# A change to a kernel

A Trainium2 kernel in Tile for eight cores. Each change is traced through the code before it is run; then its result is given, and at the end why.

## The inputs

From the reference program:

~~~python
D_MODEL = 1024
BATCH = 1
SEQ = 512
DEPTH = 1
DEC_BATCH = 1
DEC_SEQ = 512
PAST_LEN = 128
GRID_W = 64
QBLK = 128
D_PLE = 256
EPS = 1e-6
H_A = 4
DH_A = 64
W_A = H_A * 2 * DH_A
H_B = 8
KV_B = 2
REP_B = H_B // KV_B
DH_B = 64
W_B = H_B * DH_B
ROPE_THETA = 10000.0
H_C = 8
DH_C = 64
W_C = H_C * DH_C
NA_ROWS = 8
NA_COLS = 16
T5_BUCKETS = 32
T5_MAX_DIST = 128
IN_SIZES = (
    2 * H_A * DH_A, 2 * H_A * DH_A, W_A, W_A,
    W_B, KV_B * DH_B, KV_B * DH_B, W_B,
    W_C, W_C, W_C, W_C,
    3 * D_MODEL,
)
IN_W = sum(IN_SIZES)
kernel_name = "hybrid_diff_gqa_natten_encoder"
_drawn_inputs = setup_float32
def setup_float32(seed: int = 0) -> dict:
    key = jax.random.key(0)
    ks = jax.random.split(key, 20)
    f32 = jnp.float32
    def nrm(k, shape, scale):
        return jax.random.normal(k, shape, f32) * scale
    return {
        "x_prompt": nrm(ks[0], (BATCH, SEQ, D_MODEL), 1.0),
        "x_sample": nrm(ks[1], (DEC_BATCH, DEC_SEQ, D_MODEL), 1.0),
        "p_prompt": nrm(ks[2], (DEPTH, BATCH, SEQ, D_PLE), 1.0),
        "p_sample": nrm(ks[3], (DEPTH, DEC_BATCH, DEC_SEQ, D_PLE), 1.0),
        "t5_table": nrm(ks[4], (T5_BUCKETS, 2 * H_A), 0.2),
        "pre_norm_g": 1.0 + nrm(ks[5], (DEPTH, D_MODEL), 0.1),
        "w_in": nrm(ks[6], (DEPTH, D_MODEL, IN_W), D_MODEL ** -0.5),
        "lambda_qk": nrm(ks[7], (DEPTH, 4, DH_A), 0.1),
        "subln_g": 1.0 + nrm(ks[8], (DEPTH, 2 * DH_A), 0.1),
        "q_norm_g": 1.0 + nrm(ks[9], (DEPTH, DH_B), 0.1),
        "k_norm_g": 1.0 + nrm(ks[10], (DEPTH, DH_B), 0.1),
        "na_rpb": nrm(ks[11], (DEPTH, H_C, 2 * NA_ROWS - 1, 2 * NA_COLS - 1), 0.2),
        "w_branch_a": nrm(ks[12], (DEPTH, W_A, D_MODEL), W_A ** -0.5),
        "w_branch_b": nrm(ks[13], (DEPTH, W_B, D_MODEL), W_B ** -0.5),
        "w_branch_c": nrm(ks[14], (DEPTH, W_C, D_MODEL), W_C ** -0.5),
        "w_out": nrm(ks[15], (DEPTH, D_MODEL, D_MODEL), D_MODEL ** -0.5),
        "post_norm_g": 1.0 + nrm(ks[16], (DEPTH, D_MODEL), 0.1),
        "w_ple_proj": nrm(ks[17], (DEPTH, D_PLE, D_MODEL), D_PLE ** -0.5),
        "w_ple_gate": nrm(ks[18], (DEPTH, D_MODEL, D_MODEL), D_MODEL ** -0.5),
    }
def setup_float32(seed=0):
    import zlib
    import numpy as np
    out = dict(_drawn_inputs(seed))
    spreads = {}
    factors = {'q_norm_g': 8.0, 'k_norm_g': 8.0, 'na_rpb': 3.795}
    for name, (base, spread) in spreads.items():
        noise = np.random.default_rng([zlib.crc32(name.encode()), seed]).standard_normal(out[name].shape)
        drawn = base * np.exp(spread * noise) if base else spread * noise
        out[name] = __import__('jax').numpy.asarray(drawn.astype(out[name].dtype))
    for name, factor in factors.items():
        out[name] = (out[name] * factor).astype(out[name].dtype)
    return out
def setup_inputs():
    return {k: jnp.asarray(v).astype(jnp.bfloat16) for k, v in setup_float32(0).items()}
~~~

## The kernel

This version passes the check below. Parts that the changes do not touch are left out, as marked.

~~~python
import math
import contextlib
import numpy as np
import concourse.bass as bass
from concourse import mybir
from concourse.kernels.custom_comms.operand import DstId, remote_transfer
from concourse.libnrt import PhysicalAddress, get_dma_mask_from_physical, logical_to_physical_core_id
BF = mybir.dt.bfloat16
F32 = mybir.dt.float32
ACTF = mybir.ActivationFunctionType
ALU = mybir.AluOpType
AX = mybir.AxisListType
GROUPS = [list(range(8))]
ENGINES = {
    mybir.EngineType.SP, mybir.EngineType.Pool, mybir.EngineType.PE, mybir.EngineType.DVE, mybir.EngineType.Activation,
}
EPS = 1e-6
NEG = -1e30
def input_shard_spec():
    return {}
def _t5_onehot():
    rel = np.arange(-511, 512)
# ... lines 23 to 34 left out
def _rope():
    t = np.arange(512)
    row, col = (t // 64).astype(np.float32), (t % 64).astype(np.float32)
    inv = np.float32(10000.0) ** (-np.arange(16, dtype=np.float32) / np.float32(16))
    ang = np.stack([row[:, None] * inv, col[:, None] * inv], axis=1)
    ang = np.stack([ang, ang], axis=2)
    cos, sin = np.cos(ang), np.sin(ang).copy()
    sin[:, :, 0, :] *= -1.0
    return cos.reshape(512, 64), sin.reshape(512, 64)
LINES = 8
def _route_to_rank0(arm):
    rank = arm.logical % 8
    node = arm.node_id_4 & 1
    first = arm.logical - rank
    target = logical_to_physical_core_id(first, node, trn_type="TRN2")
    legal = get_dma_mask_from_physical(arm.pa.phys, target)
    use = [e for e in range(16) if legal >> e & 1][-LINES:]
    assert len(use) == LINES and target // 8 == arm.pa.phys // 8
    return rank, PhysicalAddress.from_phys(target), sum(1 << e for e in use)
def _np_bf16(a):
    return np.asarray(a).astype(mybir.dt.np(BF))
def kernel(tc, ins, outs):
# ... lines 57 to 75 left out
    scr_a = nc.dram_tensor("scr_a", [2, 1024], BF)
    scr_c = nc.dram_tensor("scr_c", [2, 576], BF)
# ... lines 78 to 83 left out
    ):
        warm = cp.tile([128, 1], F32, name="warm")
        nc.vector.memset(warm[:], 0.0)
        nc.scalar.activation(warm[:], warm[:], ACTF.Exp)
        ident = cp.tile([128, 128], BF, name="ident")
        nc.scalar.dma_start(out=ident[:], in_=ident_d[:, :])
        xt = cp.tile([128, 4, 1024], BF, name="xt", tag="s0")
        x_parts = [slice(0, 1), slice(1, 2), slice(2, 4)]
        x_loads = [[], []]
        for r in x_parts:
            for loads, src, cond in zip(x_loads, (xp, xs), (s == 0, s != 0)):
                loads.append(
                    nc.sync.dma_start(
                        out=xt[:, r, :],
# ... lines 98 to 102 left out
        def reads_x(ins, rb):
            for loads in x_loads:
                tc.add_manual_dep(
                    ins, loads[min(rb, 2)].name,
                    mybir.DependencyInfo(mybir.DependencyClass.Sync, mybir.DependencyReason.DATA),
                )
        t5t = cp.tile([32, 2], BF, name="t5t")
        oh = cp.tile([32, 1024], BF, name="oh", tag="thg")
        preg = cp.tile([128, 8], BF, name="preg")
        gq = cp.tile([128, 4, 64], BF, name="gq")
        rope = cp.tile([128, 2, 4, 64], F32, name="rope", tag="mT")
        cmask = cp.tile([128, 3, 32], BF, name="cmask")
        lam_in = cp.tile([128, 4, 64], BF, name="lam_in")
        sgc = cp.tile([128, 1], BF, name="sgc")
        fb = cp.tile([128, 2, 8, 32], BF, name="fb")
        fbm = cp.tile([128, 3, 2, 8, 32], BF, name="fbm")
        v = cp.tile([128, 4, 3, 66], BF, name="v")
        vC = cp.tile([128, 5, 2, 66], BF, name="vC")
        vT = cp.tile([128, 5, 8, 16], BF, name="vT")
        ckT = cp.tile([128, 8, 80], BF, name="ckT")
        identf = cp.tile([128, 128], F32, name="identf")
        nhalf = cp.tile([128, 16], F32, name="nhalf")
        preg32 = cp.tile([128, 8], F32, name="preg32")
        prow = cp.tile([8, 128], BF, name="prow", tag="x1T")
        tz = cp.tile([128, 2, 896], BF, name="tz")
        relb = cp.tile([2, 1024], BF, name="relb", tag="xon")
        tcols = [j * 128, 512 + j * 128, 3328 + j * 128, 3840 + j * 128, 1536 + j * 128, 2816 + j * 128, 4864 + j * 128, 4352 + j * 128]
        wTall = cp.tile([128, 8, 8, 128], BF, name="wTall", tag="s1")
        wT = [wTall[:, i] for i in range(8)]
        wV = cp.tile([128, 8, 384], BF, name="wV", tag="s2")
        xo = cp.tile([128, 1024], BF, name="xo")
        po = cp.tile([128, 256], BF, name="po")
        def wslice(col, n):
            return w_in[0, :, bass.ds(col, n)].rearrange("(k p) n -> p k n", p=128)
        def ldT(i):
            nc.sync.dma_start(out=wT[i], in_=wslice(tcols[i], 128))
        def rsqrt(out, in_, n):
            nc.gpsimd.tensor_tensor(out=out, in0=in_, in1=nhalf[:, 0:n], op=ALU.pow)
        ssq = cp.tile([128, 8], F32, name="ssq")
        rx = cp.tile([128, 8], F32, name="rx")
        hT = cp.tile([128, 8, 512], BF, name="hT", tag="s3")
        def row_factor(src, i, eng):
            junk = wk.tile([128, 1024], BF, name="junk")
            if eng:
                r = nc.scalar.activation(junk[:], src, ACTF.Square, accum_out=ssq[:, i:i + 1])
            else:
                r = nc.vector.tensor_tensor_reduce(
                    out=junk[:], in0=src, in1=src, scale=1.0, scalar=0.0, op0=ALU.mult, op1=ALU.add,
                    accum_out=ssq[:, i:i + 1],
                )
            if i < 4:
                reads_x(r.ins, i)
        def rsqrt_rows(a, b):
            nc.vector.tensor_scalar(
                out=ssq[:, a:b], in0=ssq[:, a:b], scalar1=1.0 / 1024, scalar2=EPS, op0=ALU.mult, op1=ALU.add
            )
            rsqrt(rx[:, a:b], ssq[:, a:b], b - a)
        flip = [0]
        def evac(out, in_):
            flip[0] ^= 1
            if flip[0]:
                nc.scalar.copy(out=out, in_=in_)
            else:
                nc.vector.tensor_copy(out=out, in_=in_)
        def x_half(rb, kg):
            tp = ps.tile([128, 4, 128], BF, name="tp0", tag=["tp", "S", "o", "pj"][rb], bufs=2)
            for k in range(4):
                t = nc.tensor.transpose(tp[:, k, :], xt[:, rb, (kg * 4 + k) * 128:(kg * 4 + k + 1) * 128], ident[:])
                reads_x(t.ins, rb)
            return tp
        def x_out(rb, kg, tp, act):
            rows = slice(rb * 128, (rb + 1) * 128)
            if act:
                for k in range(4 * kg, 4 * kg + 4):
                    nc.scalar.activation(hT[:, k, rows], tp[:, k - 4 * kg, :], ACTF.Copy, scale=preg32[:, k:k + 1])
            else:
                nc.vector.tensor_tensor(
                    out=hT[:, kg * 4:kg * 4 + 4, rows], in0=tp[:],
                    in1=preg[:, kg * 4:kg * 4 + 4].unsqueeze(2).to_broadcast([128, 4, 128]), op=ALU.mult,
                )
        RB = cp.tile([128, 512], F32, name="RB", tag="x1T")
        bqk = cp.tile([128, 4, 192], F32, name="bqk", tag="x1")
        bk, bq = bqk[:, :, 0:64], bqk[:, :, 64:192]
        def token_proj(rb, part):
            p = ps.tile([128, 512], F32, name="pj", bufs=2)
# ... lines 188 to 200 left out
        def projT(i):
            p = ps.tile([128, 512], F32, name="pj", bufs=2)
            for k in range(8):
                nc.tensor.matmul(p[:], lhsT=wT[i][:, k, :], rhs=hT[:, k, :], start=(k == 0), stop=(k == 7))
            return p
        def proj_halves(i, then):
            p = ps.tile([128, 512], F32, name="pj", bufs=2)
            for k in range(8):
                nc.tensor.matmul(p[:], lhsT=wT[i][:, k, :], rhs=hT[:, k, :], start=(k == 0), stop=(k == 7))
                if k == 3:
                    yield
            then(p)
            yield
        def evac_qk(p, scale, name, rev=0):
            t = cp.tile([128, 512], BF, name=name)
            o, a, r = t[:], p[:], RB[:]
            if rev:
                o, a, r = (z.rearrange("p (a b) -> p a b", b=rev) for z in (o, a, r))
                o = o[:, :, ::-1]
            nc.vector.scalar_tensor_tensor(out=o, in0=a, scalar=scale, in1=r, op0=ALU.mult, op1=ALU.mult)
            return t
        def evac_cq(p):
            t = cp.tile([128, 512], BF, name="cqT")
            o = t[:].rearrange("p (q r i) -> p r q i", q=4, r=8)[:, ::-1, :, ::-1]
            a, r = (z[:].rearrange("p (r q i) -> p r q i", q=4, r=8) for z in (p, RB))
            for qb in range(4):
                nc.vector.scalar_tensor_tensor(
                    out=o[:, :, qb], in0=a[:, :, qb], scalar=0.125, in1=r[:, :, qb], op0=ALU.mult, op1=ALU.mult
                )
            return t
        def evac_ck(p):
            a, r = (z[:].rearrange("p (r c) -> p r c", r=8) for z in (p, RB))
            nc.vector.tensor_tensor(out=ckT[:, :, 8:72], in0=a, in1=r, op=ALU.mult)
            return ckT
        def evac_cv(p):
            a, r = (z[:].rearrange("p (r c) -> p r c", r=8) for z in (p, RB))
            for g in range(5):
                m = slice(8 if g == 0 else 0, 8 if g == 4 else 16)
                c = slice(16 * g - 8 + m.start, 16 * g - 8 + m.stop)
                nc.vector.tensor_tensor(out=vT[:, g, :, m], in0=a[:, :, c], in1=r[:, :, c], op=ALU.mult)
        def cv_turn():
            tp = ps.tile([128, 5, 128], BF, name="tp", bufs=2)
            for g in range(5):
                nc.tensor.transpose(tp[:, g, :], vT[:, g].rearrange("p r m -> p (r m)"), ident[:])
            nc.vector.tensor_copy(out=vC[:, :, :, 0:64], in_=tp[:].rearrange("p g (h d) -> p g h d", h=2))
        ysend = [cp.tile([128, 512], BF, name=f"ysend{b}") for b in range(3)]
        yrecv = [cp.tile([128, 8, 64], BF, name=f"yrecv{b}") for b in range(3)]
        gT = [None] * 3
        def gate(b, p):
            gx = wk.tile([128, 512], BF, name="gx")
            nc.vector.tensor_tensor(out=gx[:], in0=p[:], in1=RB[:], op=ALU.mult)
            th = wk.tile([128, 512], BF, name="th")
            nc.scalar.activation(th[:], gx[:], ACTF.Tanh, scale=0.5)
            g = cp.tile([128, 512], BF, name=f"gT{b}")
            nc.vector.scalar_tensor_tensor(out=g[:], in0=th[:], scalar=1.0, in1=gx[:], op0=ALU.add, op1=ALU.mult)
            if b == 0:
                nc.vector.tensor_scalar(out=g[:], in0=g[:], scalar1=sg4[:], scalar2=None, op0=ALU.mult)
            gT[b] = g
        with tc.manual_schedule(engines=ENGINES):
            zeros = wk.tile([128, 512], BF, name="junk2")
            nc.vector.memset(zeros[:], 0.0)
            def keep_busy(n):
                idle = ps.tile([128, 512], F32, name="idle", tag="o", bufs=2)
                for _ in range(n):
                    nc.tensor.matmul(idle[:], lhsT=zeros[:, 0:128], rhs=zeros[:], start=True, stop=True)
# ... lines 266 to 295 left out
            tp = ps.tile([128, 8], BF, name="tp0", tag="pj", bufs=2)
# ... lines 297 to 316 left out
            tabq = cp.tile([128, 2, 4, 64], F32, name="tabq", tag="wpe")
            tabk = cp.tile([128, 2, 4, 64], F32, name="tabk")
# ... lines 319 to 326 left out
            sqk = cp.tile([128, 4, 3], F32, name="sqk")
            rqk = cp.tile([128, 4, 3], F32, name="rqk")
            sq = cp.tile([128, 4, 192], F32, name="sq", tag="pe")
            k32 = cp.tile([128, 4, 64], F32, name="k32", tag="rpk")
            k2 = cp.tile([128, 4, 64], F32, name="k2", tag="rp2")
            q32 = cp.tile([128, 4, 2, 64], F32, name="q32", tag="wg5")
            q2 = cp.tile([128, 4, 2, 64], F32, name="q2", tag="wg4")
            kn = cp.tile([128, 4, 2, 64], BF, name="kn")
            qn = cp.tile([128, 4, 2, 2, 64], BF, name="qn", tag="yo0")
            def halves_of(ap, heads):
                return ap.rearrange("p (g h f) -> p g h f", h=2, f=16) if heads == 1 else ap.rearrange(
                    "p e (g h f) -> p e g h f", h=2, f=16
                )
            def swap_k(rb):
                xv, tv, sv = (halves_of(z, 1) for z in (bk[:, rb], k2[:, rb], tabk[:, 1, rb]))
                for hh in range(2):
                    nc.gpsimd.tensor_tensor(out=tv[:, :, hh, :], in0=xv[:, :, 1 - hh, :], in1=sv[:, :, hh, :], op=ALU.mult)
            def swap_q(rb):
                xv, tv = (halves_of(z, 2) for z in (bq[:, rb].rearrange("p (e d) -> p e d", e=2), q2[:, rb]))
                sv = halves_of(tabq[:, 1, rb], 1)
                for hh in range(2):
                    nc.vector.tensor_tensor(
                        out=tv[:, :, :, hh, :], in0=xv[:, :, :, 1 - hh, :],
                        in1=sv[:, :, hh, :].unsqueeze(1).to_broadcast([128, 2, 2, 16]), op=ALU.mult,
                    )
# ... lines 352 to 377 left out
            rps = ps.tile([128, 512], F32, name="o", tag="o", bufs=2)
# ... lines 379 to 384 left out
            relp = [ps.tile([2, 512], F32, name="S", bufs=2) for _ in range(2)]
# ... lines 386 to 393 left out
            pk = []
            akT_steps = proj_halves(1, pk.append)
            next(akT_steps)
            def tok2T(src, name, act=True):
                tp = ps.tile([128, 4, 128], BF, name="tp", bufs=2)
                for rb in range(4):
                    nc.tensor.transpose(tp[:, rb, :], src(rb), ident[:])
                t = cp.tile([128, 512], BF, name=name)
                if act:
                    nc.scalar.copy(out=t[:], in_=tp[:].rearrange("p a d -> p (a d)"))
                else:
                    nc.vector.tensor_copy(out=t[:], in_=tp[:].rearrange("p a d -> p (a d)"))
                return t
# ... lines 407 to 412 left out
        wg = [cp.tile([128, 8, 512], BF, name=f"wg{c}", tag="s0" if c == 0 else f"wg{c}") for c in range(6)]
        wb = cp.tile([128, 12, 1024], BF, name="wb")
        with tc.manual_schedule(engines={mybir.EngineType.SP, mybir.EngineType.Pool}):
# ... lines 416 to 433 left out
            def load(out, in_):
                big.append(nc.sync.dma_start(out=out, in_=in_).ins)
                if len(big) > 2:
                    tc.add_manual_dep(
                        big[-1], big[-3].name,
                        mybir.DependencyInfo(mybir.DependencyClass.Sync, mybir.DependencyReason.DATA),
                    )
# ... lines 441 to 447 left out
            lprod = cp.tile([128, 2, 64], F32, name="lprod")
            lamv = lam_in[:].rearrange("p (a b) d -> p a b d", a=2)
            nc.gpsimd.tensor_tensor(out=lprod[:], in0=lamv[:, :, 0, :], in1=lamv[:, :, 1, :], op=ALU.mult)
            lsum = cp.tile([128, 2], F32, name="lsum")
            nc.vector.reduce_sum(out=lsum[:], in_=lprod[:], axis=AX.X)
            lexp = cp.tile([128, 2], F32, name="lexp")
            nc.scalar.activation(lexp[:], lsum[:], ACTF.Exp)
            nlam = cp.tile([128, 1], F32, name="nlam")
# ... lines 456 to 458 left out
            sg4 = cp.tile([128, 1], F32, name="sg4")
            nc.vector.tensor_scalar(out=sg4[:], in0=sgc[:], scalar1=0.4, scalar2=None, op0=ALU.mult)
            at = {}
            def softmax(S, bias_ap, total=None, scale=1.0, window=False):
                nmx = wk.tile([128, 1], F32, name="nmx", bufs=6)
                P = wk.tile([128, 512], BF, name="P", bufs=6)
                if window:
                    t = wk.tile([128, 512], F32, name="t", tag="t", bufs=3)
# ... lines 467 to 474 left out
                elif bias_ap is not None:
                    t = wk.tile([128, 512], F32, name="t", tag="t", bufs=3)
# ... lines 477 to 486 left out
            def transposed(P, tag="tp", n=4):
                tp = ps.tile([128, 4, 128], BF, name="tp", tag=tag, bufs=2)
                for kb in range(n):
                    at["turn"] = nc.tensor.transpose(tp[:, kb, :], P[:, kb * 128:(kb + 1) * 128], ident[:])
                PT = wk.tile([128, 4, 128], BF, name="PT", bufs=3)
                at["PT"] = nc.vector.tensor_copy(out=PT[:, 0:n, :], in_=tp[:, 0:n, :])
                return PT
            def pv(PT, v, n, chunks=4):
                o = ps.tile([128, 512], F32, name="o", bufs=2)
                for kb in range(chunks):
                    at["pv"] = nc.tensor.matmul(
                        o[:, 0:n], lhsT=PT[:, kb, :], rhs=v(kb), start=(kb == 0), stop=(kb == chunks - 1)
                    )
                return o
            def finish(b, qb, yn):
                def rows(ap):
                    if b == 2:
                        return ap.rearrange("p (r q i) -> p r q i", q=4, r=8)[:, ::-1, qb, ::-1]
                    ap = ap[:, qb * 128:(qb + 1) * 128]
                    return ap if b == 1 else ap[:, ::-1]
                tp = ps.tile([128, 4, 128], BF, name="tp", bufs=2)
# ... lines 508 to 512 left out
                )
            def exchange(cc, b):
                inc = cc.remote_dma_broadcast_einops(
                    yrecv[b][:], ysend[b][:], remote_sem=cc.sems[b], rearrange="R p (S r) -> S p R r", sizes={"r": 64}
                )
                cc.wait_inc(cc.sems[b], inc, acquire=[yrecv[b][:]])
            class TileA:
                def __init__(self, qb, m):
                    self.qb, self.m = qb, m
                def scores(self):
                    m, qb = self.m, self.qb
                    S = ps.tile([128, 512], F32, name="S", bufs=2)
                    i = nc.tensor.matmul(
                        S[:], lhsT=aqT[m * 64:(m + 1) * 64, qb * 128:(qb + 1) * 128], rhs=akT[m * 64:(m + 1) * 64, :],
                        start=True, stop=True,
                    )
                    off = 384 - 128 * qb
                    self.l = wk.tile([128, 1], F32, name="rl", bufs=6)
                    self.P = softmax(S, tz[:, m, off:off + 512], self.l[:])
                    heads_a[qb, m] = self
                    return i
                def turn(self):
                    if self.m == 0:
                        return
                    first = heads_a[self.qb, 0]
                    c = wk.tile([128, 1], F32, name="c")
                    nc.vector.reciprocal(out=c[:], in_=self.l[:])
                    nc.vector.scalar_tensor_tensor(
                        out=c[:], in0=c[:], scalar=first.l[:], in1=nlam[:], op0=ALU.mult, op1=ALU.mult
                    )
                    both = wk.tile([128, 512], BF, name="both")
                    nc.vector.scalar_tensor_tensor(
                        out=both[:], in0=self.P[:], scalar=c[:], in1=first.P[:], op0=ALU.mult, op1=ALU.add
                    )
                    self.PT = transposed(both)
                def values(self):
                    if self.m == 0:
                        return
                    o = pv(self.PT, lambda kb: v[:, kb, 0:2, 0:64], 128)
                    rl = wk.tile([128, 1], F32, name="rl", bufs=6)
                    nc.vector.reciprocal(out=rl[:], in_=heads_a[self.qb, 0].l[:])
                    y = wk.tile([128, 128], F32, name="y")
                    nc.scalar.activation(y[:], o[:, 0:128], ACTF.Copy, scale=rl[:])
                    ss = wk.tile([128, 1], F32, name="ss")
                    junk = wk.tile([128, 128], F32, name="junk2")
                    nc.vector.tensor_tensor_reduce(
                        out=junk[:], in0=y[:], in1=y[:], scale=1.0, scalar=0.0, op0=ALU.mult, op1=ALU.add,
                        accum_out=ss[:],
                    )
                    nc.vector.tensor_scalar(
                        out=ss[:], in0=ss[:], scalar1=1.0 / 128, scalar2=EPS, op0=ALU.mult, op1=ALU.add
                    )
                    r = wk.tile([128, 1], F32, name="r")
                    rsqrt(r[:], ss[:], 1)
                    yn = wk.tile([128, 128], BF, name="yn")
                    nc.vector.tensor_scalar(out=yn[:], in0=y[:], scalar1=r[:], scalar2=None, op0=ALU.mult)
                    return lambda: finish(0, self.qb, yn)
            class TileBC:
                def __init__(self, b, qb, h, qk, vv, bias):
                    self.a = (b, qb, h, qk, vv, bias)
                def scores(self):
                    b, qb, h, qk, vv, bias = self.a
                    S = ps.tile([128, 512], F32, name="S", bufs=2)
                    ql, kr = qk(h)
                    if b == 2:
                        kr = kr[:, :, 16 * qb:16 * qb + 32]
                    i = nc.tensor.matmul(
                        S[:, 0:256] if b == 2 else S[:], lhsT=ql[:, qb * 128:(qb + 1) * 128], rhs=kr, start=True, stop=True
                    )
                    self.P = softmax(S, bias(h, qb), window=b == 2, scale=rqk[:, qb, 1 + h:2 + h] if b == 1 else 1.0)
                    return i
                def turn(self, last=False):
                    self.PT = transposed(self.P, "S" if last else "tp", 2 if self.a[0] == 2 else 4)
                def values(self):
                    b, qb, h, qk, vv, bias = self.a
                    o = pv(self.PT, lambda kb: vv(h, kb, qb), 65, 2 if b == 2 else 4)
                    if h == 0:
                        heads_bc[b, qb] = wk.tile([128, 128], BF, name="yn")
                    yn = heads_bc[b, qb]
                    rl = wk.tile([128, 1], F32, name="rl", bufs=6)
                    at["rl"] = nc.vector.reciprocal(out=rl[:], in_=o[:, 64:65])
                    nc.scalar.activation(yn[:, h * 64:(h + 1) * 64], o[:, 0:64], ACTF.Copy, scale=rl[:])
                    if h == 1:
                        return lambda: finish(b, qb, yn)
            heads_a, heads_bc, late = {}, {}, {}
            tiles = [
                TileBC(1, qb, h, lambda h: (bqT[h][:], bkT[:]), lambda h, kb, qb: v[:, kb, 2, 0:65], lambda h, qb: None)
                for qb in range(4) for h in range(2)
            ]
            tiles += [TileA(qb, m) for qb in range(4) for m in range(2)]
            tiles += [
                TileBC(
                    2, qb, h, lambda h: (late["cqT"][h * 64:(h + 1) * 64, :], ckT[h * 64:(h + 1) * 64]),
                    lambda h, kb, qb: vC[:, qb + kb, h, 0:65],
                    lambda h, qb: fbm[:, (qb + 1) // 2 if qb < 3 else 2, h].rearrange("p r m -> p (r m)"),
                )
                for qb in range(4) for h in range(2)
            ]
            thg = cp.tile([128, 6, 512], BF, name="thg")
            hTo = cp.tile([128, 8, 128], BF, name="hTo")
            pT = cp.tile([128, 2, 128], BF, name="pT")
            xon = cp.tile([128, 1024], BF, name="xon", tag="xon")
            def mask_windows(n):
                nc.gpsimd.tensor_tensor(
                    out=fbm[:, n].rearrange("p h r m -> p (h r) m"), in0=fb[:].rearrange("p h r m -> p (h r) m"),
                    in1=cmask[:, n, :].unsqueeze(1).to_broadcast([128, 16, 32]), op=ALU.add,
                )
            def own_norm():
                row_factor(xo[:], 4, True)
                rsqrt_rows(4, 5)
                nc.scalar.activation(xon[:], xo[:], ACTF.Copy, scale=rx[:, 4:5])
            def own_rows():
                for kg in range(2):
                    tp = ps.tile([128, 4, 128], BF, name="tp", bufs=2)
                    for k in range(4):
                        nc.tensor.transpose(tp[:, k, :], xon[:, (kg * 4 + k) * 128:(kg * 4 + k + 1) * 128], ident[:])
                    nc.vector.tensor_tensor(
                        out=hTo[:, kg * 4:kg * 4 + 4, :], in0=tp[:],
                        in1=preg[:, kg * 4:kg * 4 + 4].unsqueeze(2).to_broadcast([128, 4, 128]), op=ALU.mult,
                    )
                tp = ps.tile([128, 4, 128], BF, name="tp", bufs=2)
                for k in range(2):
                    nc.tensor.transpose(tp[:, k, :], po[:, k * 128:(k + 1) * 128], ident[:])
                nc.vector.tensor_scalar(out=pT[:], in0=tp[:, 0:2, :], scalar1=0.5, scalar2=None, op0=ALU.mult)
            def own_gate(c):
                p = ps.tile([128, 4, 128], F32, name="pj", bufs=2)
                for i in range(4):
                    for k in range(8):
                        nc.tensor.matmul(
                            p[:, i, :], lhsT=wg[c][:, k, i * 128:(i + 1) * 128], rhs=hTo[:, k, :],
                            start=(k == 0), stop=(k == 7),
                        )
                    if i == 1:
                        yield
                with tc.issue_after(at["exp"].ins) if c == 0 else contextlib.nullcontext():
                    nc.scalar.activation(thg[:, c, :], p[:].rearrange("p a r -> p (a r)"), ACTF.Tanh, scale=0.5)
                yield
            def last_loads():
                late["wpe"] = wpe = cp.tile([128, 2, 1024], BF, name="wpe")
                load(wpe[:], ins["w_ple_proj"][0, :, :].rearrange("(k p) n -> p k n", p=128))
                late["wo"] = wo = cp.tile([128, 8, 1024], BF, name="wo", tag="s1")
                for i in range(2):
                    load(
                        wo[:, 4 * i:4 * i + 4, :],
                        ins["w_out"][0, i * 512:(i + 1) * 512, :].rearrange("(k p) n -> p k n", p=128),
                    )
                late["pgb"] = pgb = cp.tile([128, 1024], BF, name="pgb", tag="rp2")
                load(pgb[:], ins["post_norm_g"][0, :].partition_broadcast(128))
            def load_wpg(i):
                mark = wk.tile([1, 1], F32, name="mark")
                m = nc.gpsimd.memset(mark[:], 0.0).ins
                late["wpg", i] = cp.tile([128, 4, 1024], BF, name=f"wpg{i}", tag=f"s{2 + i}")
                load(
                    late["wpg", i][:],
                    ins["w_ple_gate"][0, i * 512:(i + 1) * 512, :].rearrange("(k p) n -> p k n", p=128),
                )
                tc.add_manual_dep(
                    big[-1], m.name, mybir.DependencyInfo(mybir.DependencyClass.Sync, mybir.DependencyReason.DATA)
                )
            prs = {}
            def branch_steps(b, c):
                late["p", b, c] = p = ps.tile([128, 512], F32, name="pj", bufs=2)
                for i in range(4):
                    for k in range(4):
                        at["branch"] = nc.tensor.matmul(
                            p[:, i * 128:(i + 1) * 128],
                            lhsT=wb[:, 4 * b + k, c * 512 + i * 128:c * 512 + (i + 1) * 128],
                            rhs=yrecv[b][:, 2 * k:2 * k + 2, :].rearrange("p a r -> p (a r)"),
                            start=(k == 0), stop=(k == 3),
                        )
                    if i % 2:
                        yield
            def branch_mm(b, c):
                for _ in branch_steps(b, c):
                    pass
                return late["p", b, c]
            def branch_out(b, c, p, behind=None):
                prs[b, c] = pr = wk.tile([128, 512], BF, name="pr", bufs=6)
                with tc.issue_after(behind.ins) if behind else contextlib.nullcontext():
                    nc.vector.scalar_tensor_tensor(
                        out=pr[:], in0=thg[:, 2 * b + c, :], scalar=1.0, in1=p[:], op0=ALU.add, op1=ALU.mult
                    )
            def branch(b, c):
                branch_out(b, c, branch_mm(b, c))
            def branch_sum(c):
                prs["s", c] = a2 = wk.tile([128, 512], BF, name="a2")
                nc.vector.tensor_tensor(out=a2[:], in0=prs[0, c][:], in1=prs[1, c][:], op=ALU.add)
            def once(*fs):
                for f in fs:
                    f()
                yield
            def put(name, f):
                return lambda p: late.__setitem__(name, f(p))
            gates = [proj_halves(4 + b, lambda p, b=b: gate(b, p)) for b in range(3)]
            av = [once(lambda rb=rb: token_proj(rb, 1)) for rb in range(4)]
            fill = [[av[0]]]
            cq = proj_halves(2, put("cqT", evac_cq))
            ck = proj_halves(3, evac_ck)
            cv = proj_halves(7, evac_cv)
            own = [own_gate(c) for c in range(6)]
            fill += [[cq, av[1]], [once(own_norm), cq], [ck, av[2]], [ck, av[3]], [once(own_rows), gates[0]], [gates[0]]]
            fill += [[gates[2]], [gates[2], once(last_loads)], [cv], [cv]]
            fill[5].append(once(lambda: mask_windows(0)))
            fill[6].append(once(lambda: mask_windows(1)))
            fill[7].append(once(lambda: mask_windows(2)))
            for c in (1, 2, 3, 4, 5, 0):
                fill += [[own[c]], [own[c]]]
            fill[12].append(once(cv_turn))
            fill += [[], [], []]
            with tc.collective(replica_groups=GROUPS, shared_outs=[y[:] for y in yrecv], sems=3) as cc:
                ahead = [tiles[0].scores(), tiles[1].scores()]
                with tc.issue_after(ahead[1].ins):
                    next(akT_steps)
                akT = evac_qk(pk[0], 1.0, "akT")
                for _ in gates[1]:
                    pass
                tiles[0].turn()
                done = {}
                def complete(i):
                    if done.get(i):
                        done[i]()
                    for last, b in ((15, 1), (15, 0), (23, 2)):
                        if i == last:
                            exchange(cc, b)
                            if b != 1:
                                load_wpg(b // 2)
                def step(i):
                    if i % 2 == 0 and i + 2 < len(tiles):
                        for t in tiles[i + 2:i + 4]:
                            ahead.append(t.scores())
                    if i + 1 < len(tiles):
                        tiles[i + 1].turn(**({"last": True} if i >= 21 else {}))
                    complete(i - 1)
                    done[i] = tiles[i].values()
                for i in range(23):
                    step(i)
                    for g in fill[i]:
                        with tc.issue_after(ahead[min(i + 2, 23)].ins):
                            next(g)
                b0 = branch_steps(1, 0)
                with tc.issue_after(at["turn"].ins):
                    next(b0)
                with tc.issue_after(at["branch"].ins):
                    step(23)
                with tc.issue_after(at["pv"].ins):
                    next(b0)
                with tc.issue_after(at["branch"].ins):
                    done[23]()
                branch_out(1, 0, late["p", 1, 0], at["ysend"])
                with tc.issue_after(at["yT"].ins):
                    p = branch_mm(1, 1)
                branch_out(1, 1, p, at["ysend"])
                exchange(cc, 2)
                load_wpg(1)
            for c in range(2):
                branch(0, c)
                branch_sum(c)
            wo, pgb, wpe = (late[n] for n in ("wo", "pgb", "wpe"))
            wpg = [late["wpg", i] for i in range(2)]
            every = [cp.tile([128, 2, 8, 256], BF, name=f"every{c}", tag=f"wg{c + 1}") for c in range(2)]
            with tc.collective(replica_groups=GROUPS, shared_outs=[e[:] for e in every], sems=4, stream="out") as cc:
                mT = cp.tile([128, 8, 128], BF, name="mT")
                zg = cp.tile([128, 1024], BF, name="zg", tag="x1")
                x1T = cp.tile([128, 8, 128], BF, name="x1T", tag="x1T")
                halves = [slice(0, 512), slice(512, 1024)]
                for c in range(2):
                    branch(2, c)
                    nc.vector.tensor_tensor(
                        out=mT[:, 4 * c:4 * c + 4, :].rearrange("p a r -> p (a r)"), in0=prs["s", c][:], in1=prs[2, c][:],
                        op=ALU.add,
                    )
                zp = [ps.tile([128, 512], F32, name="S", bufs=2) for _ in range(2)]
                for kg in range(2):
                    for c in range(2):
                        for k in range(4 * kg, 4 * kg + 4):
                            z_at = nc.tensor.matmul(
                                zp[c][:], lhsT=mT[:, k, :], rhs=wo[:, k, halves[c]], start=(k == 0), stop=(k == 7)
                            )
                zs = cp.tile([128, 2], F32, name="zs")
                zt = cp.tile([128, 1], F32, name="zt")
                for c in range(2):
                    junk = wk.tile([128, 512], BF, name="junk3", tag="junk")
                    nc.scalar.activation(junk[:], zp[c][:], ACTF.Square, accum_out=zs[:, c:c + 1])
                    if c == 0:
                        zt_at = nc.vector.tensor_scalar(
                            out=zs[:, 0:1], in0=zs[:, 0:1], scalar1=1.0 / 1024, scalar2=4 * EPS, op0=ALU.mult, op1=ALU.add
                        )
                    else:
                        zt_at = nc.vector.scalar_tensor_tensor(
                            out=zt[:], in0=zs[:, 1:2], scalar=1.0 / 1024, in1=zs[:, 0:1], op0=ALU.mult, op1=ALU.add
                        )
                    with tc.issue_after(zt_at.ins):
                        nc.vector.tensor_tensor(out=zg[:, halves[c]], in0=zp[c][:], in1=pgb[:, halves[c]], op=ALU.mult)
                zr = cp.tile([128, 1], F32, name="zr")
                rsqrt(zr[:], zt[:], 1)
                zdiag = cp.tile([128, 128], BF, name="zdiag")
                nc.vector.tensor_scalar(out=zdiag[:], in0=ident[:], scalar1=zr[:], scalar2=None, op0=ALU.mult)
                tps = [ps.tile([128, 4, 128], F32, name="x1p", tag="tp", bufs=2) for _ in range(2)]
                pe = cp.tile([128, 1024], BF, name="pe", tag="xon")
                with tc.issue_after(z_at.ins):
                    pp = [ps.tile([128, 512], F32, name="pp", tag="pj", bufs=2) for _ in range(2)]
                    for c in range(2):
                        for k in range(2):
                            nc.tensor.matmul(
                                pp[c][:], lhsT=pT[:, k, :], rhs=wpe[:, k, halves[c]], start=(k == 0), stop=(k == 1)
                            )
                    for src, rhs, first in ((xo, ident, True), (zg, zdiag, False)):
                        for c in range(2):
                            for k in range(4):
                                nc.tensor.matmul(
                                    tps[c][:, k, :], lhsT=src[:, (c * 4 + k) * 128:(c * 4 + k + 1) * 128], rhs=rhs[:],
                                    start=(first and k == 0), stop=(k == 3 and not first),
                                )
                for c in range(2):
                    nc.scalar.copy(out=pe[:, halves[c]], in_=pp[c][:])
                nc.scalar.copy(out=x1T[:, 0:4, :], in_=tps[0][:])
                nc.vector.tensor_copy(out=x1T[:, 4:8, :], in_=tps[1][:])
                bp = [ps.tile([128, 512], F32, name="bp", tag="pj" if i < 2 else "o", bufs=2) for i in range(4)]
                for i in range(4):
                    for k in range(8):
                        nc.tensor.matmul(
                            bp[i][:, 0:256], lhsT=x1T[:, k, :], rhs=wpg[k // 4][:, k % 4, i * 256:(i + 1) * 256],
                            start=(k == 0), stop=(k == 7),
                        )
                x1pe = cp.tile([128, 1024], BF, name="x1pe", tag="wg5")
                yo = cp.tile([128, 1024], BF, name="yo", tag="yo0")
                ths = []
                def out_gate(i):
                    ths.append(wk.tile([128, 256], BF, name="gth", tag="th"))
                    nc.scalar.activation(ths[i][:], bp[i][:, 0:256], ACTF.Tanh, scale=0.5)
                def out_row(i):
                    sl = slice(i * 256, (i + 1) * 256)
                    nc.vector.scalar_tensor_tensor(
                        out=x1pe[:, sl], in0=zg[:, sl], scalar=zr[:], in1=xo[:, sl], op0=ALU.mult, op1=ALU.add
                    )
                    nc.vector.tensor_tensor(out=x1pe[:, sl], in0=x1pe[:, sl], in1=pe[:, sl], op=ALU.add)
                def out_sum(i):
                    sl = slice(i * 256, (i + 1) * 256)
                    u = wk.tile([128, 256], BF, name="gu", tag="a2")
                    nc.vector.tensor_tensor(out=u[:], in0=ths[i][:], in1=pe[:, sl], op=ALU.mult)
                    nc.vector.tensor_tensor(out=yo[:, sl], in0=u[:], in1=x1pe[:, sl], op=ALU.add)
                for i in range(4):
                    out_row(i)
                for i in range(4):
                    out_gate(i)
                    out_sum(i)
                for si in range(2):
                    nc.scalar.dma_start(
                        out=outs[si][0, 0:64, :], in_=yo[si * 64:(si + 1) * 64, :], cond=(pid == 0),
                    )
                for arm in tc.SwitchCoreId([mybir.EngineType.Pool], n=256):
                    rank, at, mask = _route_to_rank0(arm)
                    if rank == 0:
                        cc.wait_entry_barrier(synchronizes=[e[:] for e in every])
                    for i in range(4):
                        if rank == 0:
                            cc.wait_inc(cc.sems[i], 7 * LINES, acquire=[every[i // 2][:, i % 2]])
                        else:
                            cc.remote_dma_fused([
                                remote_transfer(
                                    dst_ids=[DstId(rid=at.rid, pnc=at.pnc)], dma_engine_mask=mask,
                                    remote_sem=cc.sems[i].sem, src=yo[:, i * 256:(i + 1) * 256], dst=every[i // 2][:, i % 2, rank, :],
                                )
                            ])
                for i in range(4):
                    c, q = divmod(i, 2)
                    sl = slice(i * 256, (i + 1) * 256)
                    for si in range(2):
                        nc.sync.dma_start(
                            out=outs[si][0, 64:512, sl].rearrange("(r p) d -> p r d", p=64),
                            in_=every[c][si * 64:(si + 1) * 64, q, 1:8, :], cond=(pid == 0),
                        )
~~~

## The check

Each version is built for the chip and then run in the instruction-level simulator with its race detector on. The run must end, and the outputs must be finite and agree with the reference within bounds. A version can fail by a data race, a semaphore race, a deadlock, NaN or inf, wrong values, a read of memory that it has not written, or a refusal by the build. The simulator fills memory that was never written with NaN and refuses most reads of bytes that still belong to an earlier tile. Tile gives a tile its slot at its first write; tiles of one tag take their slots in the order in which the code first writes them, while other ready work may be reordered; a deadlock over slots is found when the kernel is built.

## Change 1, to the kernel above

~~~diff
--- before.py
+++ after.py
@@ -711,13 +711,15 @@
             cv = proj_halves(7, evac_cv)
             own = [own_gate(c) for c in range(6)]
             fill += [[cq, av[1]], [once(own_norm), cq], [ck, av[2]], [ck, av[3]], [once(own_rows), gates[0]], [gates[0]]]
-            fill += [[gates[2]], [gates[2], once(last_loads)], [cv], [cv]]
+            fill += [[gates[2]], [gates[2], once(last_loads)]]
             fill[5].append(once(lambda: mask_windows(0)))
             fill[6].append(once(lambda: mask_windows(1)))
             fill[7].append(once(lambda: mask_windows(2)))
             for c in (1, 2, 3, 4, 5, 0):
                 fill += [[own[c]], [own[c]]]
-            fill[12].append(once(cv_turn))
+                if c == 2:
+                    fill += [[cv], [cv]]
+            fill[13].append(once(cv_turn))
             fill += [[], [], []]
             with tc.collective(replica_groups=GROUPS, shared_outs=[y[:] for y in yrecv], sems=3) as cc:
                 ahead = [tiles[0].scores(), tiles[1].scores()]
~~~

### Trace

1. The hunk, in order.
- The two `[cv]` entries leave the end of the line with `[gates[2], once(last_loads)]`. `cv` is `proj_halves(7, evac_cv)`: tag `pj` (PSUM, 2 buffers), operands `wT[7]` and `hT`, result in `vT`.
- In the `for c in (1, 2, 3, 4, 5, 0)` loop, two `[cv]` entries are added after c == 2. This shifts `own[1]` and `own[2]`, which use `wg`, `hTo`, `thg` and tag `pj`.
- `cv_turn` moves from `fill[12]` to `fill[13]`. It reads `vT`, uses tag `tp` and writes `vC[:, :, :, 0:64]`.

2. Indices by hand, before the change. Entry 0 is `[av[0]]`, entries 1 to 6 are the six of the next line, 7 and 8 are `gates[2]`, and 9 and 10 are `cv`. Then come own[1] at 11 and 12, own[2] at 13 and 14, own[3] at 15 and 16, own[4] at 17 and 18, own[5] at 19 and 20, own[0] at 21 and 22. `cv_turn` at 12 is after both cv entries.

3. Indices after the change: 7 and 8 `gates[2]`, own[1] at 9 and 10, own[2] at 11 and 12, cv at 13 and 14, own[3] at 15 and 16, own[0] still at 21 and 22. The total length is unchanged, and the `mask_windows` entries 5, 6 and 7 still exist when appended. Thus `fill[13]` becomes `[cv, cv_turn step]` and `fill[14]` is `[cv]`.

4. Does cv finish at 13? `proj_halves` runs k = 0..3 and reaches `if k == 3: yield`. The first `next(g)` at i = 13 therefore stops after four matmuls. The second `next`, at i = 14, runs k = 4..7 and then `then(p)`, which is `evac_cv`. So at i = 13 the sequence is: half a projection, then `cv_turn()`, and only one step later `evac_cv`.

5. What does `cv_turn` read? `nc.tensor.transpose(tp[:, g, :], vT[:, g]...)` for g = 0..4 covers all 128 columns of each `vT[:, g]`. The only printed writer of `vT` is `evac_cv`: `out=vT[:, g, :, m]`, with m = 8:16 for g = 0, 0:16 for g = 1..3, 0:8 for g = 4. Each of these writes now follows the transposes in program order. Tile therefore records a write after a read; the transposes do not wait for the projection. The values of branch C never reach `vC`, since `cv_turn` runs only once.

6. Does anything earlier fill `vT`? The margins g = 0, m = 0:8 and g = 4, m = 8:16 are read by the transpose in the passing version, and `evac_cv` never writes them. A writer in an omitted setup line must exist for those bytes, most plausibly a clear to zero. Whether it covers all of `vT` or only the margins is left out. If all of it, the transposes read finite zeros; if only margins, they read unwritten bytes in the other columns.

7. Consequence downstream. Tiles 16 to 23 use `vC[:, qb + kb, h, 0:65]` in `pv`, first at step 16, after step 13. With a whole clear, columns 0:64 of `vC` are zeros while column 64 supplies the row sum, so `yn` is about zero and finite. Branch C's contribution to `mT` then vanishes, on every core and every schedule. The post-norm rescales the sum of branches, so the loss of one of three is large in the output.

8. Could slots deadlock first? `last_loads` at 8 writes `wo`, tag `s1`, the slot of `wTall`, which cv still reads at 13 and 14. The load waits for that release. Before the change cv also followed it, at 9 and 10. Now own[1] and own[2] stand between; they read `wg[1]` and `wg[2]`. Some of the earlier load lines are omitted, but the loads inside `last_loads` bring only `wpe`, `wo` and `pgb`, none of which own[1] or own[2] reads. PE can reach cv and free `wTall`. The `s2`/`s3` loads come at steps 16 and later, past cv.

9. Does tag `pj` close? own[2] ends at 12 with its Tanh, cv opens its tile at 13 and is evacuated at 14, own[3] opens at 15. At most one is open among these entries. `cv_turn` uses `tp`, and its copy frees that buffer without needing cv's result. No cycle or bank overlap arises; memory and shapes are unchanged, so every operand remains legal.

10. Weighing. The early read of `vT` is certain on all schedules. Its symptom depends on the omitted initialisation: zeros give finite wrong values; with margin-only clearing the transposes read unwritten bytes. A single clear of the small padded tile is the simpler explanation for the margins, so wrong values are forecast, with the unwritten read second.

Verdict before the run: it gives wrong values (chance of passing: 2 in 100).

### Result

The version produced NaN or inf.

~~~text
concourse.bass_interp.WorkerFailure: Worker process crashed during simulation: 1 (exit code 1), 2 (exit code 1), 3 (exit code 1), 4 (exit code 1), 5 (exit code 1), 6 (exit code 1), 7 (exit code 1), 8 (exit code 1)
Worker 1 raised bass_rust.NonfiniteError: tp_1064 has 65536 nan elements, 80%
(The other workers' errors are in this exception's `raised`, and on stderr.)
~~~

## Trying a fix

Steps 4 and 5 found this fault. `tp_1064` is `cv_turn`'s [128, 5, 128] tile of 81920 elements. Only the two 64-column margins are finite, 2 x 64 x 128 = 16384; the other 65536, 80%, are the columns that `evac_cv` writes at `fill[14]`, likely a margin-only clear.

~~~diff
--- before.py
+++ after.py
@@ -720,5 +720,5 @@
                 if c == 2:
                     fill += [[cv], [cv]]
-            fill[13].append(once(cv_turn))
+            fill[14].append(once(cv_turn))
             fill += [[], [], []]
             with tc.collective(replica_groups=GROUPS, shared_outs=[y[:] for y in yrecv], sems=3) as cc:
~~~

`fill[14]` becomes `[cv, cv_turn]`, and its second `next` of `cv` runs `evac_cv` before the transposes, so these wait for all of `vT`. `vC` is then written before its first use in `pv` at step 16. The new risk is the distance: `cv_turn` now directly follows the evacuation, but its `tp` buffer needs only earlier work, and `wTall` is still released at 14. No space is added. A pass is expected. Chance of passing: 94 in 100.

The patched version passed the check.

The run confirms that `cv_turn` at `fill[14]`, behind the second `next` of `cv`, gives finite and right values; the patched version was not run on a chip. The patch cures the fault. It keeps the change's place for `cv` and gives up only one fill entry between `cv_turn` and step 16. The margin-only clear remains a guess at left-out lines, which the count supports.

## Why change 1 failed

Tile takes its dependencies from the order in which the code writes the instructions, so a read written before its only printed writer does not wait for that writer; the check states that never-written bytes are NaN in the simulator. Before the change, both `cv` entries, at 9 and 10, stood ahead of `cv_turn` at 12, and that order protected the read.

On a chip (not run) the code itself shows harm: the transposes would take whatever bytes lay in `vT`, `evac_cv` would follow, and `cv_turn` never runs again, so branch C would use wrong values.

The trace in hindsight. Steps 4 and 5 reached the cause, and the index counts in steps 2 and 3 recount correctly. Step 10 went wrong in naming the symptom. It chose "A single clear of the small padded tile is the simpler explanation" without support, although step 6 had left both cases open.

The printed code favoured the other case: `evac_cv` writes every column except `m` 0:8 of `g` 0 and 8:16 of `g` 4, so only those margins need another writer, and nothing printed clears the rest. Step 7's near-zero `yn` and finite output are stated for a whole clear; they do not describe this run, whose NaN came from columns that were never written.

The deadlock and `pj` checks in steps 8 and 9 named no fault. The patched version leaves `cv` at 13 and 14 and passed, which bears out that this placement closes no cycle.

To carry over. When a split generator is moved between fill slots, find the slot of its last `next`, where its evacuation runs, and place the consumer after that. If a consumer precedes its only printed writer, do not assume that an unseen clear covers the bytes that this writer fills.
